# A change to a kernel

A Trainium2 kernel in raw Bass. Each change is traced through the code before it is run; then its result is given, and at the end why.

## The inputs

From the reference program:

~~~python
D_MODEL = 1024
BATCH = 1
SEQ = 128
DEPTH = 2
DEC_BATCH = 1
DEC_SEQ = 512
PAST_LEN = 256
GRID_W = 64
HEAD_DIM = 64
MIX_WIDTH = D_MODEL
GROUP_WIDTH = MIX_WIDTH // 4
GROUP_HEADS = GROUP_WIDTH // HEAD_DIM
GLA_HEADS = GROUP_HEADS
GLA_LOWRANK = 16
GLA_TAU = 16.0
GLA_CHUNK = 64
SWA_HEADS = GROUP_HEADS
SWA_KV_HEADS = 2
SWA_WINDOW = 128
SWA_BLOCK = 128
NA_HEADS = GROUP_HEADS
NA_KH = 8
NA_KW = 16
GDN_HEADS = GROUP_HEADS
GDN_CONV = 3
GDN_CHUNK = 64
D_FF = 2816
N_EXPERTS = 8
TOP_K = 2
D_FF_EXPERT = 1024
N_DENSE = (DEPTH + 1) // 2
N_MOE = DEPTH // 2
ROPE_BASE = 10000.0
CTX_BLOCK = 128
EPS = 1e-6
NEG_INF = -1e30
SWA_KV_WIDTH = SWA_KV_HEADS * HEAD_DIM
IN_SPLITS = [GROUP_WIDTH] * 4 + [GLA_LOWRANK] * 2 + [GROUP_WIDTH, SWA_KV_WIDTH, SWA_KV_WIDTH] + [GROUP_WIDTH] * 3 + [GROUP_WIDTH] * 4 + [GDN_HEADS] * 4
IN_COLS = sum(IN_SPLITS)
kernel_name = 'hybrid_parallel_heads_diffusion_step'
~~~

The reference program's inputs, by name, type and shape:

~~~text
x_prompt: float32 [1, 128, 1024]
x_sample: float32 [1, 512, 1024]
cache_swa_k: float32 [1, 2, 2, 256, 64]
cache_swa_v: float32 [1, 2, 2, 256, 64]
cache_na_k: float32 [1, 2, 4, 256, 64]
cache_na_v: float32 [1, 2, 4, 256, 64]
state_gla: float32 [1, 2, 2, 4, 64, 64]
state_gdn: float32 [1, 2, 2, 4, 64, 64]
c: float32 [1, 1024]
c_ctx: float32 [1024]
w_mod: float32 [2, 1024, 6144]
b_mod: float32 [2, 6144]
norm1_g: float32 [2, 1024]
norm2_g: float32 [2, 1024]
w_in: float32 [2, 1024, 3376]
w_out: float32 [2, 1024, 1024]
gla_wup: float32 [2, 2, 16, 256]
gla_bup: float32 [2, 2, 256]
gla_onorm: float32 [2, 64]
swa_qnorm: float32 [2, 64]
swa_knorm: float32 [2, 64]
swa_sink: float32 [2, 4]
na_qnorm: float32 [2, 64]
na_knorm: float32 [2, 64]
na_rpb: float32 [2, 4, 15, 31]
gdn_conv: float32 [2, 3, 768]
gdn_alog: float32 [2, 2, 4]
gdn_dtbias: float32 [2, 2, 4]
gdn_onorm: float32 [2, 64]
ffn_w1: float32 [1, 1024, 2816]
ffn_w3: float32 [1, 1024, 2816]
ffn_w2: float32 [1, 2816, 1024]
moe_router: float32 [1, 1024, 8]
moe_w1: float32 [1, 8, 1024, 1024]
moe_w3: float32 [1, 8, 1024, 1024]
moe_w2: float32 [1, 8, 1024, 1024]
~~~

## The kernel

This version passes the check below. Parts that the changes do not touch are left out, as marked.

~~~python
from contextlib import ExitStack
import numpy as np
import concourse.bass as bass
from concourse import mybir
F32 = mybir.dt.float32
BF16 = mybir.dt.bfloat16
F16 = mybir.dt.float16
ALU = mybir.AluOpType
ACT = mybir.ActivationFunctionType
AX = mybir.AxisListType
P = 128
D = 1024
KT = D // P
NP_TOK, NS_TOK = 128, 512
T = NP_TOK + NS_TOK
# ... lines 16 to 18 left out
L = 64
# ... lines 20 to 25 left out
SLOT = KT * WCOL
# ... lines 27 to 31 left out
CAP = 128
# ... lines 33 to 37 left out
AQ, AK, AV, AR, SQ, SK, NQ, NK, DQ, DK, DV, DR, SMALL = 0, 2, 4, 6, 8, 10, 11, 13, 15, 17, 19, 21, 23
NBLK = 24
R_BETA, R_DEC = 32, (64, 96)
C_N1, C_N2, C_BMOD, C_BUP, C_AON, C_SQN, C_SKN, C_SINK, C_NQN, C_NKN, C_CONV, C_ALOG, C_DTB, C_DON, C_EPS, C_ONE, \
    C_ZERO = 0, 8, 16, 64, 68, 69, 70, 71, 75, 76, 77, 95, 96, 97, 98, 99, 100
NPAR = 101
OA, OB, OC, OD = 0, 2, 4, 6
def build(nc, A):
    with ExitStack() as ctx:
        def sb(name, shape, dt=F32):
            return ctx.enter_context(nc.sbuf_tensor(name, shape, dt))
        def sem(name):
            return ctx.enter_context(nc.semaphore(name))
        xT = sb("xT", [P, KT, T])
        hT = sb("hT", [P, KT, T])
        pj = sb("pj", [P, NBLK, T])
# ... lines 54 to 63 left out
        incl = sb("incl", [P, 2, 2, L], BF16)
# ... lines 65 to 80 left out
        before = sb("before", [P, P], BF16)
        tokid = sb("tokid", [P, 5], F16)
        block_expert = sb("block_expert", [P, BLOCKS], mybir.dt.int32)
        ps = ctx.enter_context(nc.psum_tensor("ps", [P, 8 * 512], F32))
# ... lines 85 to 88 left out
        rpb = pj[:, 0:8, :].rearrange("p a b -> p (a b)")[:, 0:4 * 16 * L].rearrange(
# ... lines 90 to 92 left out
        def pair(n):
            return ps[:, (n % 4) * 1024:(n % 4) * 1024 + T]
        def bank(n, w=512):
            return ps[:, n * 512:n * 512 + w]
        def halves(region, n):
            return region.bitcast(F16)[:, 0:n], region.bitcast(F16)[:, n:2 * n]
        def split_slot(phase, n):
            at = (wk[:, 0:SLOT], wk[:, SLOT:2 * SLOT], scr[:, 0:SLOT], scr[:, SLOT:2 * SLOT])
            return halves(at[n % (4 if phase == "ffn" else 2)], SLOT)
        def split_h(phase):
            region = pj[:, 16:24, :].rearrange("p a b -> p (a b)") if phase == "ffn" else scr
# ... lines 104 to 122 left out
        names = """front_sq front_sum front_r decay_ready decay_read decay_in decay_ln blocks_ready ht_ready
# ... lines 124 to 130 left out
            f_free f_exp hid_ready out_stored states_out new_kv cache_in attn_done gdn_cols gdn_cols_in gdn_cols_ex gdn_mm gdn_el gdn_cp""".split()
        S = {n: sem(n) for n in names}
# ... lines 133 to 189 left out
        def split_hi(act, phase, n, shift=0, hshift=0):
            act.wait_ge(w_loaded[n % NSLOT], shift * 16 + 16 * uses(n))
            nc.scalar.mul(split_slot(phase, n)[0], ring[:, n % NSLOT, :], W_SCALE).then_inc(S["w_high"], 1)
            n_hi["act"] += 1
        def split_lo(dve, phase, n, shift=0, hshift=0):
            n_hi["dve"] += 1
            dve.wait_ge(S["w_high"], hshift + n_hi["dve"])
            nc.vector.scalar_tensor_tensor(split_slot(phase, n)[1], ring[:, n % NSLOT, :], W_SCALE,
                                           split_slot(phase, n)[0], ALU.mult, ALU.subtract).then_inc(w_used, 1)
# ... lines 199 to 202 left out
        def split_dve(dve, phase):
            hi, lo = split_h(phase)
            for a in range(0, KT, 4):
                n_h["dve"] += 1
                dve.wait_ge(S["h_high"], n_h["dve"])
                nc.vector.tensor_tensor(lo[:, a:a + 4, :], hT[:, a:a + 4, :], hi[:, a:a + 4, :], ALU.subtract)
# ... lines 209 to 224 left out
        def mod_pe(pe, l):
            pe.wait_ge(S["c_padded"], l + 1)
            for j in range(N_MOD):
                pe.wait_ge(w_loaded[(base_mod[l] + j) % NSLOT], 16 * uses(base_mod[l] + j))
                w = slot3(base_mod[l] + j)
                for k in range(KT):
                    mm = nc.tensor.matmul(ps[0:MROW, 0:WCOL], padded[:, k, PAD - 2 * j:PAD - 2 * j + MROW], w[:, k, :],
# ... lines 232 to 237 left out
            for m in range(2):
                nc.tensor.matmul(ps[:, 512 + MROW * m:512 + MROW * (m + 1)], mrows[:, m * P:(m + 1) * P],
# ... lines 240 to 242 left out
        def mod_dve(dve, l):
# ... lines 244 to 248 left out
            nc.vector.tensor_copy(mrows, ps[0:MROW, 0:WCOL])
            meet("dve", dve)
            meet("dve", dve)
            for m in range(2):
                nc.vector.tensor_tensor(mod[:, m::2, :],
                                        ps[:, 512 + MROW * m:512 + MROW * (m + 1)].rearrange("p (j s) -> p j s", s=2),
                                        par[:, l, C_BMOD + m:C_BMOD + 48:2].unsqueeze(2).to_broadcast([P, N_MOD, 2]),
# ... lines 256 to 259 left out
            for w, c in ((0, C_N1), (1, C_N2)):
                nc.vector.scalar_tensor_tensor(s1[:, w], mod[:, 24 * w + 8:24 * w + 16, :], 1.0,
                                               par[:, l, c:c + 8].unsqueeze(2).to_broadcast([P, 8, 2]),
                                               ALU.add, ALU.mult)
            meet("dve", dve)
        def mod_act(act, l):
            for _ in range(4):
                meet("act", act)
        rstd = wk[:, 2 * SLOT:2 * SLOT + T]
        def norm_dve(dve, call, early):
# ... lines 270 to 276 left out
            for k in range(0, KT + 2, 2):
                if k < KT:
                    nc.vector.tensor_tensor(hT[:, k:k + 2, :], xT[:, k:k + 2, :],
                                            rstd.unsqueeze(1).to_broadcast([P, 2, T]), ALU.mult).then_inc(S["normed_v"], 1)
# ... lines 281 to 338 left out
        def in_evac(who, eng, l):
# ... lines 340 to 349 left out
            for j in range(0 if who == "dve" else 1, N_PROD, 2):
                eng.wait_ge(S["prod_ready"], l * N_PROD + j + 1)
                src = pair(j) if j < NBLK else pair(j)[:, 0:V_COLS]
                dst = pj[:, j, :] if j < NBLK else vtok[:, j - NBLK, :]
                if who == "dve":
                    nc.vector.tensor_scalar(dst, src, 1.0 / W_SCALE, None, ALU.mult).then_inc(S["prod_free_v"], 1)
                else:
                    nc.scalar.mul(dst, src, 1.0 / W_SCALE).then_inc(S["prod_free_a"], 1)
# ... lines 358 to 390 left out
        def front_dve(dve, l):
            nc.vector.memset(hT[:, OA:OA + 2, :], 0.0)
            nc.vector.memset(hT[:, OD:OD + 2, :], 0.0)
            for n, (x, nb) in enumerate(((SQ, 3), (NQ, 4))):
                at = 3 * n * T
                nc.vector.tensor_tensor(wk[:, at:at + nb * T].rearrange("p (b t) -> p b t", b=nb), pj[:, x:x + nb, :],
                                        pj[:, x:x + nb, :], ALU.mult).then_inc(S["front_sq"], 1)
# ... lines 398 to 403 left out
            nc.vector.scalar_tensor_tensor(decay_z, scr[:, 0:4 * T], 2.0, decay_z, ALU.mult,
                                           ALU.subtract).then_inc(S["decay_in"], 1)
            dve.wait_ge(S["front_r"], 2 * l + 1)
            for b in range(3):
                g = par[:, l, C_SQN:C_SQN + 1] if b < 2 else par[:, l, C_SKN:C_SKN + 1]
                x = pj[:, SQ + b, :]
# ... lines 410 to 412 left out
            nc.vector.tensor_tensor(decay_z, scr[:, 0:4 * T], decay_z, ALU.subtract)
# ... lines 414 to 417 left out
            for b in range(4):
                g = par[:, l, C_NQN:C_NQN + 1] if b < 2 else par[:, l, C_NKN:C_NKN + 1]
                x = pj[:, NQ + b, :]
# ... lines 421 to 424 left out
            x = pj[:, SQ:SQ + 3, NP_TOK:T]
            r = wk[:, 0:3 * NS_TOK].rearrange("p (b t) -> p b t", b=3)
            nc.vector.tensor_tensor(r, ps[:, 0:3 * 512].rearrange("p (b t) -> p b t", b=3),
                                    cossin[:, 1, :].unsqueeze(1).to_broadcast([P, 3, NS_TOK]), ALU.mult)
            nc.vector.tensor_tensor(x, x, cossin[:, 0, :].unsqueeze(1).to_broadcast([P, 3, NS_TOK]), ALU.mult)
# ... lines 430 to 432 left out
        def front_pe(pe, l):
            for j in range(4):
                for a, b in PIECES:
                    mm = nc.tensor.matmul(pair(j)[:, a:b], wup[:, l, j, :], pj[0:32, SMALL, a:b], start=True, stop=True)
# ... lines 437 to 449 left out
            for b in range(3):
                mm = nc.tensor.matmul(bank(b), rot[:, :], pj[:, SQ + b, NP_TOK:T], start=True, stop=True)
# ... lines 452 to 481 left out
        spare = pj[:, 0:8, :].rearrange("p a b -> p (a b)")[:, 4 * 16 * L:4 * 16 * L + 2 * 256].rearrange(
# ... lines 483 to 487 left out
        def pd(d, b, j=0):
            o = (4 * d + b) * 512 + P * j
            return ps[:, o:o + P].rearrange("p (g c) -> p g c", g=2)
        def wd(i, d):
            return buf(i)[:, P * d:P * d + P]
        def fd(d, b, j=0, n=1):
            o = (4 * d + b) * 512 + P * j
            return ps[:, o:o + P * n]
# ... lines 496 to 507 left out
        def gla_front_dve(dve, l, s, it, i, ahead):
            for d, t in enumerate(chunks(i, s, ahead)):
                q, k, v = (pj[:, b:b + 2, bass.ds(t, L)] for b in (AQ, AK, AV))
                last = L - 1 if d == 0 else 0
                decay = cols[:, 4 + 2 * d:6 + 2 * d].unsqueeze(2)
# ... lines 513 to 518 left out
                nc.vector.tensor_tensor(w4(A_KE)[:, d], w4(A_KI)[:, d], decay.to_broadcast([P, 2, L]),
# ... lines 520 to 525 left out
        def gla_dve(dve, l, s, it, i, front):
            ts = chunks(i, s)
            for d in range(2):
                dve.wait_ge(S["gla_prod"][d], it + 1)
                nc.vector.tensor_tensor(w4(A_AM)[:, d], pd(d, 0), incl[:, d], ALU.mult)
# ... lines 531 to 535 left out
            for d, t in enumerate(ts):
# ... lines 537 to 539 left out
                nc.vector.tensor_tensor(st, st, cols[:, 2 * d:2 * d + 2].unsqueeze(2).to_broadcast([P, 2, L]), ALU.mult)
# ... lines 541 to 543 left out
        def waited(pe, out):
            nc.tensor.matmul(out, incl[:].rearrange("p d g c -> p (d g c)")[:, 0:P], incl[:, 0, 0, :],
                             start=True, stop=True)
        def corner(d, b):
            o = (4 * d + b) * 512 + 448
            return ps[:, o:o + L]
# ... lines 550 to 571 left out
        def loop_pipelined(eng, l, front, step):
            for s, (_, n) in enumerate(STEPS):
# ... lines 574 to 590 left out
        def scan_out_dve(dve, l, ob, gate, gain):
            meet("dve", dve)
            x = hT[:, ob:ob + 2, :]
            gt = pj[:, gate:gate + 2, :]
# ... lines 595 to 606 left out
        def scan_out_act(act, l, gate):
            meet("act", act)
            sigmoid(act, l, wk[:, 2 * T:4 * T], pj[:, gate:gate + 2, :].rearrange("p b t -> p (b t)")).then_inc(
# ... lines 610 to 613 left out
        CONV_E = ((wk[:, 6 * T:8 * T], pj[:, 5:7, :].rearrange("p b t -> p (b t)")) * 2)[0:3]
        def row(n):
            return pj[:, n, :]
        def conv_dve(dve, l):
            z = row(0)
            nc.vector.tensor_scalar(z, pj[:, SMALL, :], par[:, l, C_DTB:C_DTB + 1], None, ALU.add)
# ... lines 620 to 622 left out
            nc.vector.tensor_tensor(row(1), row(1), z, ALU.subtract).then_inc(S["row_in"], 1)
            def conv(q):
                for b in (2 * q, 2 * q + 1):
                    nc.vector.tensor_scalar(tmp(b), pj[:, DQ + b, :], tap(b, 1), None, ALU.mult)
                dve.drain()
                for b in (2 * q, 2 * q + 1):
                    for a, e in STREAMS:
                        nc.vector.scalar_tensor_tensor(tmp(b)[:, a + 1:e], pj[:, DQ + b, a:e - 1], tap(b, 0),
                                                       tmp(b)[:, a + 1:e], ALU.mult, ALU.add)
                dve.drain()
                for b in (2 * q, 2 * q + 1):
                    for a, e in STREAMS:
                        nc.vector.scalar_tensor_tensor(tmp(b)[:, a:e - 1], pj[:, DQ + b, a + 1:e], tap(b, 2),
# ... lines 636 to 639 left out
            def silu(q):
                dve.wait_ge(S["conv_exp"], 3 * l + q + 1)
                x, y = pj[:, DQ + 2 * q:DQ + 2 * q + 2, :], wk[:, 2 * q * T:(2 * q + 2) * T]
# ... lines 643 to 650 left out
                for j in range(0, 4, 2):
                    nc.vector.tensor_copy(scan[:, 4 - 4 * n + j, :], pair(j)).then_inc(S["spread_free_v"], 1)
            conv(0)
            conv(1)
            dve.wait_ge(S["row_exp"], l + 1)
            nc.vector.scalar_tensor_tensor(z, z, 0.0, row(1), ALU.max, ALU.add)
            dve.drain()
            nc.vector.tensor_scalar(z, z, row(3)[:, 0:1], -1.0, ALU.mult, ALU.mult)
            dve.drain()
            scan_chunks(row(4), z, 0, 64, 96)
            scan_chunks(row(4), z, 1, 96, 128)
            dve.drain().then_inc(S["row_scanned"], 1)
            silu(0)
            spread(0)
            conv(2)
            silu(1)
            spread(1)
            cols_dve(dve, l)
            for q in range(2):
                dve.wait_ge(S["conv_r"], 2 * l + q + 1)
                for b in (2 * q, 2 * q + 1):
                    x = pj[:, DQ + b, :]
                    nc.vector.scalar_tensor_tensor(x, x, L ** -0.5 if q == 0 else 1.0, tmp(b), ALU.mult, ALU.mult)
                if q == 0:
                    silu(2)
            meet("dve", dve)
        def conv_pe(pe, l):
            for n, (r, rows_, src) in enumerate(((R_BETA, 8, row(2)), (None, 4, row(4)))):
                pe.wait_ge(S["row_exp" if n == 0 else "row_scanned"], l + 1)
                if n:
                    pe.wait_ge(S["spread_free_v"], 4 * l + 2)
                    pe.wait_ge(S["spread_free_a"], 4 * l + 2)
                for j in range(4):
                    r0 = R_DEC[j // 2] if r is None else r
                    for a, b in PIECES:
                        mm = nc.tensor.matmul(pair(j)[:, a:b], sel[r0:r0 + rows_, j, :], src[r0:r0 + rows_, a:b],
                                              start=True, stop=True)
                mm.then_inc(S["spread_ready"], 1)
            pe.wait_ge(S["spread_free_v"], 4 * l + 4)
            pe.wait_ge(S["spread_free_a"], 4 * l + 4)
            cols_pe(pe, l)
            for q in range(2):
                if q:
                    pe.wait_ge(S["gdn_cols_in"], l + 1)
                pe.wait_ge(S["conv_sq"], 2 * l + q + 1)
                for b in (2 * q, 2 * q + 1):
                    for p0, p1 in PIECES:
                        mm = nc.tensor.matmul(pair(b)[:, p0:p1], blk[:, :], tmp(b)[:, p0:p1], start=True, stop=True)
                mm.then_inc(S["conv_sum"], 1)
            meet("pe", pe)
        def conv_act(act, l):
            zero, one = par[:, l, C_ZERO:C_ZERO + 1], par[:, l, C_ONE:C_ONE + 1]
            def spread(n):
                act.wait_ge(S["spread_ready"], 2 * l + n + 1)
                for j in range(1, 4, 2):
                    nc.scalar.copy(scan[:, 4 - 4 * n + j, :], pair(j)).then_inc(S["spread_free_a"], 1)
            act.wait_ge(S["row_in"], l + 1)
            nc.scalar.activation(row(1), row(1), ACT.Exp, bias=zero)
            nc.scalar.activation(row(3)[:, 0:1], par[:, l, C_ALOG:C_ALOG + 1], ACT.Exp, bias=zero, scale=1.0)
            sigmoid(act, l, row(2), pj[:, SMALL, :])
            nc.scalar.activation(row(1), row(1), ACT.Ln, bias=one, scale=1.0)
            act.drain().then_inc(S["row_exp"], 1)
            for q in range(3):
                act.wait_ge(S["conv_ready"], 3 * l + q + 1)
                if q == 2:
                    act.wait_ge(S["conv_sq"], 2 * l + 1)
                sigmoid(act, l, CONV_E[q], wk[:, 2 * q * T:(2 * q + 2) * T]).then_inc(S["conv_exp"], 1)
                if q == 1:
                    spread(0)
            spread(1)
            cols_act(act, l)
            for q in range(2):
                act.wait_ge(S["conv_sum"], 2 * l + q + 1)
                for b in (2 * q, 2 * q + 1):
                    nc.scalar.activation(tmp(b), pair(b), ACT.Ln, bias=par[:, l, C_EPS:C_EPS + 1], scale=1.0)
                act.drain()
                r = wk[:, 2 * q * T:(2 * q + 2) * T]
                nc.scalar.activation(r, r, ACT.Exp, bias=zero, scale=-0.5).then_inc(S["conv_r"], 1)
            meet("act", act)
        WAVES = ((0, 0, 0), (1, 2, 8), (1, 4, 6), (1, 6, 4), (1, 8, 2))
# ... lines 731 to 737 stand in the diff
        def interleave(early, late):
            n, at = 0, {}
            for w in range(NW + 1):
                for i in range(8):
                    for wave, names in ((w - 1, late[i]), (w, early[i])):
                        if 0 <= wave < NW:
                            for name in names:
                                n += 1
                                at[wave, name] = n
            return at
        PE_AT = interleave([(x,) for x in EARLY], [(x,) for x in LATE])
        DVE_AT, ACT_AT = interleave(DVE_EARLY, DVE_LATE), interleave(ACT_EARLY, ACT_LATE)
        def gdn_wait(eng, kind, l, w, name):
            at = {"gdn_mm": PE_AT, "gdn_el": DVE_AT, "gdn_cp": ACT_AT}[kind]
            eng.wait_ge(S[kind], l * len(at) + at[w, name])
        pjf = pj[:, 0:8, :].rearrange("p a b -> p (a b)")
        csb = pj[:, 7, 0:80]
        c_gc, c_end, c_last, c_beta, c_egc, c_kec, c_gl, c_egb = (pj[:, 7, 80 + 40 * j:120 + 40 * j] for j in range(8))
# ... lines 756 to 768 stand in the diff
            return x[:, 256 * d:256 * d + 256].rearrange("p (g c) -> p g c", g=2)
        def gdir4(x, d):
            return x[:, 256 * d:256 * d + 256].rearrange("p (g n c) -> p g n c", g=2, n=2)
        def gtok(w, d):
            a = WAVES[w][1 + d]
            return slice(a * L, a * L + 2 * L)
        def gchunk(w, d, m):
            a = WAVES[w][1 + d] + m
            return slice(a * L, a * L + L)
        def gcols(c, w, d):
            a = WAVES[w][1 + d]
            return c.rearrange("p (a e) -> p e a", e=4)[:, 2 * d:2 * d + 2, a:a + 2].unsqueeze(3).to_broadcast([P, 2, 2, L])
        def gcol(c, w, d, g, m):
            j = 4 * (WAVES[w][1 + d] + m) + 2 * d + g
            return c[:, j:j + 1]
        def gunits():
            for d in range(2):
                for g in range(2):
                    for m in range(2):
                        for p in range(2):
                            yield d, g, m, 4 * d + 2 * g + m, slice(64 * p, 64 * p + 64)
        def alternate(x, v, which):
            return x.rearrange("p (n two s) -> p n two s", two=2, s=2 ** v)[:, :, which, :]
        def blocks_of(x, v):
            return x.rearrange("p (n s) -> p n s", s=2 ** v)
        def cols_pe(pe, l):
            for a in range(10):
                at = slice(a * L, a * L + L)
                for p in range(2):
                    out = ps[64 * p:64 * p + 64, 7 * 512 + 128 + 8 * a:7 * 512 + 136 + 8 * a]
                    decays = ident[64:P, 64:P].rearrange("p (d x) -> p d x", d=2)[:, :, p:p + 3:2]
                    nc.tensor.matmul(out[:, 0:4].rearrange("p (d g) -> p d g", d=2), row(4)[64:P, at], decays,
                                     start=True, stop=True)
                    mm = nc.tensor.matmul(out[:, 4:8], row(2)[:, at], ident[:, R_BETA + p:R_BETA + p + 7:2],
                                          start=True, stop=True)
            mm.then_inc(S["gdn_cols"], 1)
        def cols_dve(dve, l):
            tt = nc.vector.tensor_tensor
            dve.wait_ge(S["gdn_cols"], l + 1)
            nc.vector.tensor_copy(csb, ps[:, 7 * 512 + 128:7 * 512 + 208])
            tt(eye, incl[:, 0, 0], incl[:, 1, 0], ALU.mult)
            dve.wait_ge(S["spread_free_a"], 4 * l + 4)
            last = c_last.rearrange("p (a e) -> p e a", e=4)
            nc.vector.tensor_copy(last[:, 0:2], scan[:, 0:2, L - 1::L])
            nc.vector.tensor_copy(last[:, 2:4], scan[:, 2:4, 0::L])
            dve.drain()
            cs = csb.rearrange("p (a e) -> p a e", e=8)
            nc.vector.tensor_copy(c_gc.rearrange("p (a e) -> p a e", e=4), cs[:, :, 0:4])
            nc.vector.tensor_copy(c_beta.rearrange("p (a e) -> p a e", e=4), cs[:, :, 4:8])
            tt(c_end.rearrange("p (a e) -> p a e", e=4), c_last.rearrange("p (a e) -> p a e", e=4), cs[:, :, 0:4], ALU.subtract)
            dve.drain().then_inc(S["gdn_cols_in"], 1)
        def cols_act(act, l):
            act.wait_ge(S["gdn_cols_in"], l + 1)
            nc.scalar.activation(pj[:, 7, 240:360], pj[:, 7, 80:200], ACT.Exp,
                                 bias=par[:, l, C_ZERO:C_ZERO + 1]).then_inc(S["gdn_cols_ex"], 1)
        def cols_end_dve(dve, l):
# ... lines 825 to 851 stand in the diff
                    if v < 5:
                        nc.tensor.matmul(blocks_of(gbank(w, 1)[h, c], v), xt, alternate(us, v, d), start=True, stop=True)
                    c = slice(256 + 32 * u, 256 + 32 * u + 32)
                    mm = nc.tensor.matmul(blocks_of(gbank(w, 1)[h, c], v), us, alternate(xt, v, 1 - d),
                                          start=True, stop=True)
            elif x == "W":
                gdn_wait(pe, "gdn_el", l, w, "x5")
                for d, g, m, u, h in gunits():
                    c = 2 * L * (u % 4)
                    mm = nc.tensor.matmul(gbank(w, 2 + d)[h, c:c + 2 * L], gunit(w, G_XT, u)[h],
                                          gbuf(w, G_KB, 1024)[h, 2 * L * u:2 * L * u + 2 * L], start=True, stop=True)
            elif x == "NQ":
# ... lines 864 to 871 stand in the diff
                    gdn_wait(pe, "gdn_cp", l, w, "nm")
                    gdn_wait(pe, "gdn_el", l, w, "qn")
                    if w:
                        gdn_wait(pe, "gdn_el", l, w - 1, "s1")
                else:
                    gdn_wait(pe, "gdn_el", l, w, "s0")
                s = WAVES[w][0]
                for d, g, m, u, h in gunits():
                    if m != (n if d == 0 else 1 - n):
                        continue
# ... lines 882 to 890 stand in the diff
            x = (LATE if late else EARLY)[i]
            if x == "P":
                if w >= 2:
                    gdn_wait(act, "gdn_mm", l, w - 2, "C1")
                for d in range(2):
                    for g in range(2):
                        for m in range(2):
                            nc.scalar.activation(gunit(w, G_E, 4 * d + 2 * g + m), scan[:, 2 * d + g, gchunk(w, d, m)],
                                                 ACT.Relu, bias=gcol(c_gc, w, d, g, m), scale=-1.0)
                for d in range(2):
                    nc.scalar.activation(gdir(gbuf(w, G_QD), d), scan[:, 2 * d:2 * d + 2, gtok(w, d)], ACT.Exp, bias=zero)
                act.drain()
                nc.scalar.activation(gbuf(w, G_E), gbuf(w, G_E), ACT.Exp, bias=zero, scale=-1.0).then_inc(S["gdn_cp"], 1)
            elif x[0] == "U" and x != "U0":
                gdn_wait(act, "gdn_mm", l, w, x)
                nc.scalar.copy(gbuf(w, G_US), gbank(w, 0)).then_inc(S["gdn_cp"], 1)
            elif x == "W":
                gdn_wait(act, "gdn_mm", l, w, "W")
# ... lines 909 to 915 stand in the diff
                      gbuf(w, G_AT).rearrange("p (d u c) -> p d u c", d=2, u=4),
                      lvl[:, v, :, 0, :].unsqueeze(2).to_broadcast([P, 2, 4, L]), ALU.mult)
        def gdn_dve(dve, l, w, i, late):
            tt = nc.vector.tensor_tensor
            x = (LATE if late else EARLY)[i]
            ident8 = eye.unsqueeze(1).to_broadcast([P, 8, L])
            def g8(n):
                return gbuf(w, n).rearrange("p (u c) -> p u c", u=8)
            if x == "P":
                gdn_wait(dve, "gdn_cp", l, w, "ex")
                for d in range(2):
# ... lines 927 to 935 stand in the diff
            elif x == "U0":
                gdn_wait(dve, "gdn_mm", l, w, "U0")
                tt(g8(G_X), ident8, gbank(w, 0).rearrange("p (u c) -> p u c", u=8), ALU.subtract).then_inc(S["gdn_el"], 1)
            elif x[0] == "U":
                v = int(x[1])
                if v == 1:
# ... lines 942 to 954 stand in the diff
                        ins = tt(kb[:, d, 1], gdir4(gbank(w, 2), d), gcols(c_egb, w, d), ALU.mult)
# ... lines 956 to 966 stand in the diff
            elif x[0] == "X":
                v = int(x[1])
                gdn_wait(dve, "gdn_mm", l, w, x)
                for d in range(2):
                    half = slice(256 * d, 256 * d + 256)
                    if v < 5:
                        y = alternate(gbuf(w, G_X)[:, half], v, d)
                        tt(y, y, blocks_of(gbank(w, 1)[:, 128 * d:128 * d + 128], v), ALU.subtract)
                    y = alternate(gbuf(w, G_XT)[:, half], v, 1 - d)
                    ins = tt(y, y, blocks_of(gbank(w, 1)[:, 256 + 128 * d:384 + 128 * d], v), ALU.subtract)
# ... lines 977 to 983 stand in the diff
                dve.drain()
                s = WAVES[w][0]
                for d in range(2):
                    m = n if d == 0 else 1 - n
                    for g in range(2):
                        st, c = st_d[s][:, d, g], L * (2 * d + g)
                        nc.vector.scalar_tensor_tensor(st, st, gcol(c_gl, w, d, g, m), gbank(w, 2)[:, c:c + L],
                                                       ALU.mult, ALU.add)
                    o = hT[:, OD:OD + 2, gchunk(w, d, m)]
                    ins = tt(o, o, gbank(w, 3)[:, 2 * L * d:2 * L * d + 2 * L].rearrange("p (g c) -> p g c", g=2), ALU.add)
                ins.then_inc(S["gdn_el"], 1)
        def gdn_all_pe(pe, l):
            for w in range(NW + 1):
                for i in range(8):
                    if w > 0:
                        gdn_pe(pe, l, w - 1, LATE[i])
                    if w < NW:
                        gdn_pe(pe, l, w, EARLY[i])
        def gdn_all_act(act, l):
            for w in range(NW + 1):
                for i in range(8):
                    if w > 0:
                        gdn_act(act, l, w - 1, i, True)
                    if w < NW:
                        gdn_act(act, l, w, i, False)
        def gdn_all_dve(dve, l):
            cols_end_dve(dve, l)
            dve.drain()
            for w in range(NW + 1):
                for i in range(8):
                    if w > 0:
                        gdn_dve(dve, l, w - 1, i, True)
                    if w < NW:
                        gdn_dve(dve, l, w, i, False)
        def attn_units():
            for t in range(5):
                for kind in "BC":
                    for h in range(4):
                        if kind == "B":
                            p, q, k, o, c, vc = h // 2, SQ + h % 2, SK, OB + h % 2, 0, L * (h // 2)
                            loc = [0] if t == 0 else list(range(max(1, t - 1), min(4, t + 1) + 1))
                        else:
                            p, q, k, o, c, vc = h % 2, NQ + h // 2, NK + h // 2, OC + h // 2, 1 + h // 2, P + L * h
                            loc = [0] if t == 0 else [1, 2, 3, 4]
                        yield dict(t=t, kind=kind, h=h, hs=slice(64 * p, 64 * p + 64), q=q, k=k, o=o, c=c, vc=vc,
                                   loc=loc, ctx=0 if t == 0 else 2, nl=P * len(loc), n=P * len(loc) + (PAST if t else 0))
        UN = list(attn_units())
        NU = len(UN)
        def lbuf(u):
            return wk[:, (u % 3) * 800:(u % 3) * 800 + 800]
        def ptbuf(u):
            return wk[:, 2400 + (u % 2) * 768:2400 + (u % 2) * 768 + 768]
        def attn_scores(pe, u, base):
            x = UN[u]
            if u >= 2:
                pe.wait_ge(S["lg_ready"], base + u - 1)
            q = pj[x["hs"], x["q"], x["t"] * P:(x["t"] + 1) * P]
            b = 2 * (u % 2)
            mm = nc.tensor.matmul(bank(b)[:, 0:x["nl"]], q,
                                  pj[x["hs"], x["k"], x["loc"][0] * P:(x["loc"][-1] + 1) * P], start=True, stop=True)
            if x["ctx"]:
                mm = nc.tensor.matmul(bank(b + 1)[:, 0:PAST], q, ck[x["hs"], x["c"], :], start=True, stop=True)
            mm.then_inc(S["sc_ready"], 1)
        def attn_pv(pe, u, base):
            x = UN[u]
            pe.wait_ge(S["pt_copied"], base + u + 1)
            if u >= 2:
                pe.wait_ge(S["pv_free"], base + u - 1)
            vs = [vtok[:, t, x["vc"]:x["vc"] + L] for t in x["loc"]] + [cv[:, j, x["vc"]:x["vc"] + L]
                                                                       for j in range(x["ctx"])]
            for j, v in enumerate(vs):
                mm = nc.tensor.matmul(bank(6 + u % 2)[x["hs"], 0:P], v, ptbuf(u)[:, j * P:(j + 1) * P],
                                      start=(j == 0), stop=(j == len(vs) - 1))
            mm.then_inc(S["pv_ready"], 1)
        def attn_pe(pe, l):
            base = l * NU
            pe.wait_ge(S["cache_in"], 80 * (l + 1))
            attn_scores(pe, 0, base)
            attn_scores(pe, 1, base)
            for u in range(NU):
# ... lines 1064 to 1068 left out
                for j in range(UN[u]["n"] // P):
                    mm = nc.tensor.transpose(ps[:, 4 * 512 + j * P:4 * 512 + (j + 1) * P],
# ... lines 1071 to 1076 left out
        def attn_dve(dve, l):
# ... lines 1078 to 1080 left out
            nc.vector.tensor_tensor(r3, r3, nmask[:, 0, :].unsqueeze(1).to_broadcast([P, 64, L]), ALU.mult)
            dve.drain()
            nc.vector.tensor_tensor(r3, r3, nmask[:, 1, :].unsqueeze(1).to_broadcast([P, 64, L]), ALU.add)
            dve.drain()
            def logits(u):
# ... lines 1086 to 1092 left out
                elif x["kind"] == "B":
# ... lines 1094 to 1127 left out
        def attn_act(act, l):
# ... lines 1129 to 1134 left out
            for u in range(NU + 1):
# ... lines 1136 to 1141 left out
                if u > 0:
# ... lines 1143 to 1147 left out
                    nc.scalar.copy(ptbuf(v)[:, 0:n], ps[:, 4 * 512:4 * 512 + n]).then_inc(S["pt_copied"], 1)
# ... lines 1149 to 1173 left out
        def residual(d, src, g):
            for s, (a, b) in enumerate(STREAMS):
                ins = nc.vector.scalar_tensor_tensor(xT[:, d, a:b], src[:, a:b], mod[:, g + d, s:s + 1],
                                                     xT[:, d, a:b], ALU.mult, ALU.add)
            return ins
# ... lines 1179 to 1187 left out
        flat = pj[:, :, :].rearrange("p a b -> p (a b)")
# ... lines 1189 to 1216 left out
        def msplit(n):
            at = (wk[:, 0:SLOT], wk[:, SLOT:2 * SLOT], scr[:, 0:SLOT], scr[:, SLOT:2 * SLOT], flat[:, 0:SLOT],
                  flat[:, 12288:12288 + SLOT])
            return halves(at[n % NRING], SLOT)
# ... lines 1221 to 1229 left out
        def router_pe(pe):
            for t in range(5):
                for k in range(KT):
                    mm = nc.tensor.matmul(ps[:, t * NE:(t + 1) * NE], hT[:, k, t * P:(t + 1) * P], rt[:, k, :],
                                          start=(k == 0), stop=(k == KT - 1))
            mm.then_inc(S["rt_logits"], 1)
            for g in range(10):
                if g == 7:
                    pe.wait_ge(S["rt_chosen"], 1)
                    for t in range(6):
                        for u in range(min(t + 1, 5)):
                            mm = nc.tensor.matmul(ps[:, t * NE:(t + 1) * NE], before32 if u == t else ones[:, :],
# ... lines 1242 to 1261 left out
        def router_dve(dve):
            tt, ts = nc.vector.tensor_tensor, nc.vector.tensor_scalar
            one = ones[:, 0:1].to_broadcast([P, CAP])
# ... lines 1265 to 1267 left out
            nc.vector.tensor_copy(wk[:, 0:5 * NE], ps[:, 0:5 * NE])
            dve.drain()
            nc.vector.tensor_reduce(att[:, 0:5], lg3, AX.X, ALU.max)
            for t in range(5):
                le = lg3[:, t].unsqueeze(2).to_broadcast([P, NE, NE])
                lf = lg3[:, t].unsqueeze(1).to_broadcast([P, NE, NE])
                tt(cmp[:, t], lf, le, ALU.is_gt)
                tt(ceq[:, t], lf, le, ALU.is_equal)
            dve.drain()
            tt(lg3, lg3, att[:, 0:5].unsqueeze(2).to_broadcast([P, 5, NE]), ALU.subtract).then_inc(S["rt_shift"], 1)
            for t in range(5):
                tt(ceq[:, t], ceq[:, t], tri[:, :, :], ALU.mult)
            dve.drain()
            tt(wk[:, 256:576], wk[:, 256:576], wk[:, 640:960], ALU.add)
# ... lines 1282 to 1290 left out
            count = ps[:, 5 * NE:6 * NE]
            ts(blocks, count, 0.5, None, ALU.is_gt)
            for j in range(1, -(-T // CAP)):
                ts(t0, count, CAP * j + 0.5, None, ALU.is_gt)
                dve.drain()
                tt(blocks, blocks, t0, ALU.add)
                dve.drain()
            c = cmp[:, 0]
            tt(c, blocks.unsqueeze(1).to_broadcast([P, NE, NE]), tri[:, :, :], ALU.mult)
# ... lines 1300 to 1302 left out
            tt(end, base, blocks, ALU.add)
            dve.drain()
            tt(cb, end.unsqueeze(1).to_broadcast([P, BLOCKS, NE]),
               count_up[:, 0:BLOCKS].unsqueeze(2).to_broadcast([P, BLOCKS, NE]), ALU.is_le)
# ... lines 1307 to 1313 left out
            for t in range(5):
                nc.vector.scalar_tensor_tensor(at_e[:, t * NE:(t + 1) * NE], base, float(CAP), ps[:, t * NE:(t + 1) * NE],
                                               ALU.mult, ALU.add)
            dve.drain()
            for c in range(2):
                tt(picked[c], nth[c], at_e, ALU.mult)
# ... lines 1320 to 1328 left out
            tt(wk[:, 64:64 + 5 * NE], wk[:, 64:64 + 5 * NE], chosen, ALU.mult)
            dve.drain()
            nc.vector.tensor_reduce(att[:, 5:10], ge3, AX.X, ALU.add)
            for c in range(2):
                tt(picked[2 + c], nth[c], wk[:, 64:64 + 5 * NE], ALU.mult)
# ... lines 1334 to 1338 left out
            for c in range(2):
                tt(gates[:, 5 * c:5 * c + 5], gates[:, 5 * c:5 * c + 5], att[:, 5:10], ALU.mult)
            dve.drain().then_inc(S["slots_ready"], 1)
        def onehot_dve(dve, b):
            if b >= 1:
                dve.wait_ge(S["tab_mm"], b)
            for j in range(10):
                ins = nc.vector.tensor_scalar(onehot[:, j, :], count_up, float(CAP * b), slot_f[:, j:j + 1], ALU.add, ALU.is_equal)
            ins.then_inc(S["oh_ready"], 1)
# ... lines 1348 to 1371 left out
        def x_dve(dve, b):
            for g in range(2):
                dve.wait_ge(S["xg_high"], 2 * b + g + 1)
                at = slice(4 * g, 4 * g + 4)
                nc.vector.tensor_tensor(xg[1][:, at, :].rearrange("p k s -> p (k s)"), bank(2 + g),
                                        xg[0][:, at, :].rearrange("p k s -> p (k s)"), ALU.subtract).then_inc(S["xg_low"], 1)
# ... lines 1378 to 1390 left out
        def extra_act(act, b):
# ... lines 1392 to 1395 left out
            if b > 10:
                s, half = (b - 11) // 2, (b - 11) % 2
                for j in range(4):
                    ins = nc.scalar.activation(diag[:, j, :], ident[:, :], ACT.Identity, bias=par[:, 1, C_ZERO:C_ZERO + 1],
                                               scale=mod[:, 40 + 4 * half + j, s:s + 1])
                ins.then_inc(S["diag_ready"], 1)
# ... lines 1402 to 1413 left out
        def moe_split_act(act, n):
# ... lines 1415 to 1417 left out
            nc.scalar.mul(msplit(n)[0], mring(n), W_SCALE).then_inc(S["m_high"], 1)
        def moe_split_dve(dve, n):
            dve.wait_ge(S["m_high"], n + 1)
            nc.vector.scalar_tensor_tensor(msplit(n)[1], mring(n), W_SCALE, msplit(n)[0], ALU.mult,
                                           ALU.subtract).then_inc(S["m_used"], 1)
# ... lines 1423 to 1530 left out
        def hid_dve(dve, q):
            dve.wait_ge(S["hd_high"], q + 1)
            hi, lo = (x.rearrange("p c s -> p (c s)") for x in hid_buf(q))
            nc.vector.tensor_tensor(lo, bank(6 + q % 2)[:, 0:256], hi, ALU.subtract).then_inc(S["hd_low"], 1)
# ... lines 1535 to 1564 left out
        def act_buf(i):
            return w3k(halves(pj[:, 8 + 2 * (i % 2):10 + 2 * (i % 2), :].rearrange("p a b -> p (a b)"), 2 * T), 2)
# ... lines 1567 to 1593 left out
        def up_act(act, item, q0):
            for c in range(2):
# ... lines 1596 to 1599 left out
                sigmoid(act, 0, pj[:, 12 + c, :], pair(q), 1.0 / W_SCALE).then_inc(S["f_exp"], 1)
        def up_dve(dve, item, q0):
            hi, lo = act_buf(item)
            for c in range(2):
                e = pj[:, 12 + c, :]
# ... lines 1605 to 1615 left out
                nc.vector.tensor_tensor(lo[:, c, :], e, hi[:, c, :], ALU.subtract).then_inc(S["hid_ready"], 1)
# ... lines 1617 to 1659 left out
        def moe_sp(sp):
# ... lines 1661 to 1666 left out
            for n, x in enumerate(MSEQ):
# ... lines 1668 to 1674 left out
                elif n == NSLOT:
# ... lines 1676 to 1683 left out
        def _(sp):
# ... lines 1685 to 1695 left out
            consts = [(ident, "ident"), (ones, "ones"), (blk, "blk"), (rot, "rot"), (sel, "sel"),
                      (cmask, "cmask"), (incl, "incl"), (lvl, "lvl"), (swamask, "swamask"), (nmask, "nmask"),
# ... lines 1698 to 1725 left out
        def _(pool):
            for l in range(DEPTH):
# ... lines 1728 to 1737 left out
                pool.dma_start(A["new_k"][l], pj[:, SK, 0:NP_TOK]).then_inc(S["states_out"], 16)
                pool.dma_start(A["new_nk"][l], pj[:, NK:NK + 2, 0:NP_TOK]).then_inc(S["states_out"], 16)
# ... lines 1740 to 1745 left out
        def _(pe):
# ... lines 1747 to 1770 left out
        def _(act):
# ... lines 1772 to 1799 left out
        def _(dve):
# ... lines 1801 to 1844 left out
def constants():
# ... lines 1846 to 1869 left out
    c["incl"] = np.broadcast_to(inc[:, :, None, :], (P, 2, 2, L))
# ... lines 1871 to 1956 left out
BITS = ("cmask", "incl", "lvl", "tri", "before")
# ... lines 1958 to 1982 left out
~~~

## The check

Each version is built for the chip and then run in the instruction-level simulator with its race detector on. The run must end, and the outputs must be finite and agree with the reference within bounds. A version can fail by a data race, a semaphore race, a deadlock, NaN or inf, wrong values, a read of memory that it has not written, or a refusal by the build. The simulator fills memory that was never written with NaN and refuses most reads of bytes that still belong to an earlier tile.

## Change 1, to the kernel above

~~~diff
--- before.py
+++ after.py
@@ -731,7 +731,7 @@
         NW = len(WAVES)
         EARLY = ("P", "U0", "U1", "X1", "U2", "X2", "U3", "X3")
         LATE = ("U4", "X4", "U5", "X5", "W", "NQ", "C0", "C1")
-        DVE_EARLY = (("lv0", "lv1"), ("x0",), ("qk",), ("x1",), ("kb",), ("x2",), ("ke",), ("x3",))
+        DVE_EARLY = (("lv0", "qk", "lv1"), ("x0",), (), ("x1",), ("kb",), ("x2",), ("ke",), ("x3",))
         DVE_LATE = (("lv5",), ("x4",), ("qd",), ("x5",), (), ("qn",), ("s0",), ("s1",))
         ACT_EARLY = (("ex",), (), ("us1",), (), ("us2",), (), ("us3",), ())
         ACT_LATE = (("us4",), (), ("us5",), (), ("wk",), ("nm",), (), ())
@@ -756,13 +756,19 @@
         eye = pj[:, 7, 400:400 + L]
         wave_b = [work[:, :, :].rearrange("p a b -> p (a b)"), hT[:, OB:OB + 4, :].rearrange("p a b -> p (a b)")]
         wave_a = ring[:, :, :].rearrange("p a b -> p (a b)")
-        (G_E, G_QD, G_AT, G_LV0, G_LV1, G_X, G_XT, G_US, G_W, _, G_KB, _, G_QK, G_KE, G_N) = range(15)
+        (G_E, G_QD, G_AT, G_LV0, G_LV1, G_X, G_XT, G_US, G_W, _, G_KB, _, G_KQ, _, G_N) = range(15)
         def gbuf(w, n, size=512):
             if w % 2 == 0:
                 return wave_a[:, 512 * n:512 * n + size]
             return wave_b[0][:, 512 * n:512 * n + size] if n < 10 else wave_b[1][:, 512 * (n - 10):512 * (n - 10) + size]
         def gunit(w, n, u):
             return gbuf(w, n)[:, L * u:L * u + L]
+        def gke(w, u):
+            return gbuf(w, G_KQ, 1024)[:, 2 * L * u:2 * L * u + L]
+        def gqk(w, u):
+            return gbuf(w, G_KQ, 1024)[:, 2 * L * u + L:2 * L * u + 2 * L]
+        def gpairs(w, n):
+            return ps[:, 4 * (w % 2) * 512:(4 * (w % 2) + 2) * 512].rearrange("p (u k c) -> p u k c", k=2, c=L)[:, :, n]
         def gbank(w, n):
             return bank(4 * (w % 2) + n)
         def gdir(x, d):
@@ -825,27 +831,26 @@
             dve.wait_ge(S["gdn_cols_ex"], l + 1)
             nc.vector.tensor_tensor(c_egb, c_egc, c_beta, ALU.mult)
         def gdn_pe(pe, l, w, x):
-            K, Q, V = ((lambda h, g, at, r=r: pj[h, r + g, at]) for r in (DK, DQ, DV))
+            K, V = ((lambda h, g, at, r=r: pj[h, r + g, at]) for r in (DK, DV))
             if x == "P":
                 if w >= 2:
                     gdn_wait(pe, "gdn_el", l, w - 2, "s1")
                 for d, g, m, u, h in gunits():
                     at, c = gchunk(w, d, m), slice(L * u, L * u + L)
-                    nc.tensor.matmul(gbank(w, 0)[h, c], K(h, g, at), K(h, g, at), start=True, stop=True)
-                    nc.tensor.matmul(gbank(w, 1)[h, c], K(h, g, at), Q(h, g, at), start=True, stop=True)
+                    qk = 2 * L * (u % 4)
+                    nc.tensor.matmul(gbank(w, d)[h, qk:qk + 2 * L].rearrange("p (k c) -> p k c", k=2), K(h, g, at),
+                                     pj[h, DQ + g:DK + g + 1:2, at], start=True, stop=True)
                     nc.tensor.matmul(gbank(w, 2)[h, c], K(h, g, at), ident[h, h], start=True, stop=True)
                     mm = nc.tensor.matmul(gbank(w, 3)[h, c], V(h, g, at), ident[h, h], start=True, stop=True)
             elif x[0] == "U":
                 v = int(x[1])
-                gdn_wait(pe, "gdn_el", l, w, "lv0" if v == 0 else f"x{v - 1}")
+                gdn_wait(pe, "gdn_el", l, w, "qk" if v == 0 else f"x{v - 1}")
                 for d, g, m, u, h in gunits():
                     mm = nc.tensor.matmul(gbank(w, 0)[h, L * u:L * u + L], gunit(w, (G_LV0, G_LV1)[v % 2], u)[h],
                                           ident[h, h] if v == 0 else gunit(w, G_X, u)[h], start=True, stop=True)
             elif x[0] == "X":
                 v = int(x[1])
                 gdn_wait(pe, "gdn_cp", l, w, f"us{v}")
-                if v == 1:
-                    gdn_wait(pe, "gdn_el", l, w, "qk")
                 for d, g, m, u, h in gunits():
                     us, xt = gunit(w, G_US, u)[h], gunit(w, G_XT, u)[h]
                     c = slice(32 * u, 32 * u + 32)
@@ -864,8 +869,9 @@
                 gdn_wait(pe, "gdn_cp", l, w, "wk")
                 for d, g, m, u, h in gunits():
                     wk_ = gbuf(w, G_W, 1024)[h, 2 * L * u + L:2 * L * u + 2 * L]
-                    nc.tensor.matmul(gbank(w, 0)[h, L * u:L * u + L], wk_, gunit(w, G_KE, u)[h], start=True, stop=True)
-                    mm = nc.tensor.matmul(gbank(w, 1)[h, L * u:L * u + L], wk_, gunit(w, G_QK, u)[h], start=True, stop=True)
+                    qk = 2 * L * (u % 4)
+                    mm = nc.tensor.matmul(gbank(w, d)[h, qk:qk + 2 * L], wk_,
+                                          gbuf(w, G_KQ, 1024)[h, 2 * L * u:2 * L * u + 2 * L], start=True, stop=True)
             else:
                 n = int(x[1])
                 if n == 0:
@@ -882,9 +888,9 @@
                     c = slice(L * (2 * d + g), L * (2 * d + g) + L)
                     st, wv_ = st_d[s][h, d, g], gbuf(w, G_W, 1024)[h, 2 * L * u:2 * L * u + L]
                     nc.tensor.matmul(gbank(w, 2)[h, c], gunit(w, G_N, u)[h], st, start=True, stop=False)
-                    nc.tensor.matmul(gbank(w, 2)[h, c], gunit(w, G_KE, u)[h], wv_, start=False, stop=True)
+                    nc.tensor.matmul(gbank(w, 2)[h, c], gke(w, u)[h], wv_, start=False, stop=True)
                     nc.tensor.matmul(gbank(w, 3)[h, c], st, gunit(w, G_QD, u)[h], start=True, stop=False)
-                    mm = nc.tensor.matmul(gbank(w, 3)[h, c], wv_, gunit(w, G_QK, u)[h], start=False, stop=True)
+                    mm = nc.tensor.matmul(gbank(w, 3)[h, c], wv_, gqk(w, u)[h], start=False, stop=True)
             mm.then_inc(S["gdn_mm"], 1)
         def gdn_act(act, l, w, i, late):
             zero = par[:, l, C_ZERO:C_ZERO + 1]
@@ -909,7 +915,7 @@
                 nc.scalar.copy(gbuf(w, G_W, 1024), ps[:, (4 * (w % 2) + 2) * 512:(4 * (w % 2) + 4) * 512]).then_inc(S["gdn_cp"], 1)
             elif x == "NQ":
                 gdn_wait(act, "gdn_mm", l, w, "NQ")
-                nc.scalar.mul(gbuf(w, G_N), gbank(w, 0), -1.0).then_inc(S["gdn_cp"], 1)
+                nc.scalar.mul(gbuf(w, G_N).rearrange("p (u c) -> p u c", u=8), gpairs(w, 0), -1.0).then_inc(S["gdn_cp"], 1)
         def level(w, v):
             tt = nc.vector.tensor_tensor
             return tt(gbuf(w, (G_LV0, G_LV1)[v % 2]).rearrange("p (d u c) -> p d u c", d=2, u=4),
@@ -927,9 +933,14 @@
                     tt(gdir(gbuf(w, G_AT), d), scan[:, 4 + 2 * d:6 + 2 * d, gtok(w, d)], gdir(gbuf(w, G_E), d), ALU.mult)
                 dve.drain()
                 gdn_wait(dve, "gdn_mm", l, w, "P")
-                tt(gbuf(w, G_AT), gbank(w, 0), gbuf(w, G_AT), ALU.mult)
+                tt(g8(G_AT), gpairs(w, 1), g8(G_AT), ALU.mult)
                 dve.drain()
                 level(w, 0).then_inc(S["gdn_el"], 1)
+                e4 = gbuf(w, G_E).rearrange("p (d u c) -> p d u c", d=2, u=4)
+                tt(e4, e4, incl[:, :, 0, :].unsqueeze(2).to_broadcast([P, 2, 4, L]), ALU.mult)
+                dve.drain()
+                tt(gbuf(w, G_KQ, 1024).rearrange("p (u k c) -> p u k c", k=2, c=L)[:, :, 1], gpairs(w, 0), g8(G_E),
+                   ALU.mult).then_inc(S["gdn_el"], 1)
                 level(w, 1)
                 dve.drain()
                 tt(g8(G_XT), ident8, g8(G_LV0), ALU.subtract).then_inc(S["gdn_el"], 1)
@@ -942,13 +953,7 @@
                     gdn_wait(dve, "gdn_el", l, w, "lv1")
                 if v < 5:
                     ins = level(w, v + 1)
-                if v == 1:
-                    tt(gbuf(w, G_QK).rearrange("p (d u c) -> p d u c", d=2, u=4),
-                       gbank(w, 1).rearrange("p (d u c) -> p d u c", d=2, u=4),
-                       incl[:, :, 0, :].unsqueeze(2).to_broadcast([P, 2, 4, L]), ALU.mult)
-                    dve.drain()
-                    tt(gbuf(w, G_QK), gbuf(w, G_QK), gbuf(w, G_E), ALU.mult).then_inc(S["gdn_el"], 1)
-                elif v == 2:
+                if v == 2:
                     kb = gbuf(w, G_KB, 1024).rearrange("p (d g n k c) -> p d k g n c", d=2, g=2, n=2, k=2)
                     for d in range(2):
                         tt(kb[:, d, 0], gdir4(gbank(w, 3), d), gcols(c_beta, w, d), ALU.mult)
@@ -956,11 +961,12 @@
                     ins.then_inc(S["gdn_el"], 1)
                 elif v == 3:
                     for d in range(2):
-                        ins = tt(gdir4(gbuf(w, G_KE), d), gdir4(gbank(w, 2), d), gcols(c_kec, w, d), ALU.mult)
+                        ke = gbuf(w, G_KQ, 1024).rearrange("p (d g n k c) -> p d k g n c", d=2, g=2, n=2, k=2)
+                        ins = tt(ke[:, d, 0], gdir4(gbank(w, 2), d), gcols(c_kec, w, d), ALU.mult)
                     ins.then_inc(S["gdn_el"], 1)
                 elif v == 4:
                     ins.then_inc(S["gdn_el"], 1)
-                else:
+                elif v == 5:
                     for d in range(2):
                         ins = tt(gdir(gbuf(w, G_QD), d), gdir(gbuf(w, G_QD), d), pj[:, DQ:DQ + 2, gtok(w, d)], ALU.mult)
                     ins.then_inc(S["gdn_el"], 1)
@@ -977,7 +983,7 @@
                 ins.then_inc(S["gdn_el"], 1)
             elif x == "NQ":
                 gdn_wait(dve, "gdn_mm", l, w, "NQ")
-                tt(gbuf(w, G_QD), gbuf(w, G_QD), gbank(w, 1), ALU.subtract).then_inc(S["gdn_el"], 1)
+                tt(g8(G_QD), g8(G_QD), gpairs(w, 1), ALU.subtract).then_inc(S["gdn_el"], 1)
             elif x[0] == "C":
                 n = int(x[1])
                 gdn_wait(dve, "gdn_mm", l, w, x)
~~~

### Trace

1. Inventory, in the diff's order.
- `DVE_EARLY`: `qk` moves from index 2 to between `lv0` and `lv1`; index 2 becomes empty.
- Buffers: `G_KQ` takes slots 12 and 13 (1024 columns). New helpers are `gke`, `gqk` and `gpairs` (two banks).
- PE "P": one matmul with an N=128 moving operand writes bank `d`. U0 waits on `qk`; the wait in X1 goes.
- PE "NQ": one 128-wide matmul per unit. PE "C": operand names change.
- ACT "NQ": reads `gpairs(w, 0)`.
- DVE "P": AT from `gpairs(w, 1)`, then E masked in place, then QK. DVE U1 loses its QK block; U3 writes KE interleaved; `else` becomes `elif v == 5`.
- DVE "NQ": reads `gpairs(w, 1)`.

2. Do the increments still match the table? DVE "P" now posts `level(w, 0)`, then the QK product, then the XT subtract, matching `("lv0", "qk", "lv1")`. U0 posts x0. U1 posts nothing, matching `()`. For w=0 the values are lv0=1, qk=2, lv1=3, x0=4, x1=5, kb=6, x2=7, ke=8, x3=9. In a middle trip (w=1), index 0 has late lv5 of wave 0 first, then lv0, qk, lv1 of wave 1, as `gdn_all_dve` calls late before early. At w=NW only late names remain. The number of names is unchanged, so `l * len(at)` holds for layer 1.

3. What does v=1 do under the new branches? It runs `ins = level(w, 2)` without an increment. The old `else` would have caught v=1 once its branch was gone; `elif v == 5` prevents a false `qd` increment. U4 still takes its own branch.

4. Is `level(w, 2)` complete before PE U2 reads LV0? U2 waits for `x1`, posted by a later Vector instruction. The Trainium skill's PSUM page calls the VectorE queue strict FIFO. The two `kb` halves also stand behind one increment on the last, so this form is not new. The old LV0 reader on PE, U0, was waited for before x0, and the XT subtract is covered by the wait on `lv1`.

5. PE "P" operands. `DQ + g:DK + g + 1:2` is 15:18:2 for g=0, rows 15 and 17, and 16:19:2 for g=1, rows 16 and 18. So k=0 is Q and k=1 is K, with K stationary. The moving shape is [64, 2, 64], 128 columns. The output for u=0 is bank 0 columns 0:128; u=3, 384:512; u=4 (d=1), bank 1 columns 0:128; u=7, 384:512. No output crosses a bank. `gpairs` divides 1024 columns into u=8, k=2, c=64, so unit u starts at 128u, in bank u//4. This agrees. AT takes n=1 (K with K), QK takes n=0 (K with Q), as before.

6. Is any P result overwritten early? U0 writes bank 0, which now holds KQ data of units 0 to 3. It waits on `qk`, behind both the AT and the QK reads. X1 writes bank 1, and PE passed the same `qk` wait at U0. Removing `gdn_wait(pe, "gdn_el", l, w, "qk")` from X1 loses nothing. XT reaches X1 through us1, U1 and x0, with x0 later than lv1. No cycle arises: `qk` needs only mm P and ACT's ex, both earlier.

7. Masking E in place: who else needs the unmasked E? Its first product into AT is followed by `dve.drain()`, and the printed readers are only AT and QK. ACT finished with `ex` before DVE started, and its next write to this parity waits on C1 of that wave. The next `dve.drain()` separates the E write from its read. Old `(psum * incl) * E` and new `psum * (E * incl)` are equal with a 0/1 mask. The operand `incl[:, :, 0, :].unsqueeze(2)` broadcasts over four units of each d, as in the removed line.

8. Slots: index 12 with size 1024 in `wave_b[1]` is 1024:2048; N is 2048:2560, the end of 4 * 640. In `wave_a`, KQ is 6144:7168 and N starts at 7168. No overlap. QK is written earlier than before. For w=2, the last readers of the slot are PE's C1 of wave 0; DVE's write follows mm P of wave 2, which PE issues after waiting on s1 of wave 0. For waves 0 and 1 it follows mm P. Releases of ring and hT by earlier phases stand in lines left out.

9. KE: `p (d g n k c) -> p d k g n c`, index `[:, d, 0]`, starts unit 4d+2g+n at 128u. `gke` reads 128u:128u+64 and `gqk` 128u+64:128u+128. Both halves exist before NQ: qk early, ke in U3, and PE waits on x5 at W. C0 and C1 read the same.

10. NQ output: the stationary operand is the k half of W. The 128-wide result has the KE product at k=0 and the QK product at k=1. ACT negates `gpairs(w, 0)` into N in unit order; DVE subtracts `gpairs(w, 1)` from `g8(G_QD)`, also in unit order. Accumulation in C is unchanged. Before NQ writes, ACT's us5 read of bank 0 precedes wk, and DVE's x5 read of bank 1 was waited for at W.

11. Are the two NQ readers on separate banks? Formerly ACT read bank 0 and DVE bank 1. Now `gpairs(w, 0)` and `gpairs(w, 1)` each span banks 0 and 1 of the wave, on all partitions. ACT waits on `gdn_mm` NQ and DVE waits on the same value; nothing orders `nm` and `qn`. The bytes are disjoint (columns 128u..+64 against 128u+64..+64) and both are reads. The Trainium skill's PSUM page says that a ScalarE read with a VectorE read of one bank and quadrant collides on the chip, even at disjoint columns. On silicon this is a hazard in every wave. A race in the usual sense needs a write, and here neither reader writes PSUM; the bytes do not even overlap. Whether the check's detector counts two reads is not shown by any printed line.

12. Are there bank conflicts with a write? PE's next write of the same wave after NQ is C0 into banks 2 and 3, behind `nm` and `qn`. P of wave w+2 writes banks 0 and 1 after s1, which follows C1, itself behind both reads. U0 is behind `qk`. Every write against a read is ordered.

13. Weighing: counts, layouts, slot lifetimes and arithmetic close. The one open place, and the riskiest new access, is the pair of unordered reads in NQ. Its write side closes with `gdn_wait(pe, "gdn_cp", l, w, "nm")` and the `qn` wait beside it; the read pair is closed only if the check demands a write for a conflict. The forecast is a narrow pass, with a PSUM bank conflict as the one likely way to fail.

Verdict before the run: it passes the check (chance of passing: 62 in 100).

### Result

The version failed with a data race.

~~~text
PsumBankConflict: PSUM bank conflict (core 0): Activation READ(ps) and the earlier DVE READ(ps) both use PSUM bank 0, partitions 0-31, and nothing orders them: the earlier instruction is DVE instruction #451 and engine Activation is only synchronized with DVE instructions through #445.
Prior Instruction I-22878 : DVE TensorTensor wait:S[gdn_mm]>=19 out=[dt.float32@ring_set+512:[[8192, 128], [1, 512]]] in=[dt.float32@ring_set+512:[[8192, 128], [1, 512]], dt.float32@ps_set+64:[[4096, 128], [128, 8], [1, 64]]] op=AluOpType.subtract  update:S[gdn_el]++1
Current Instruction I-19847 : ACT Activation wait:S[gdn_mm]>=19 out=[dt.float32@ring_set+7168:[[8192, 128], [1, 512]]] in=[dt.float32@ps_set:[[4096, 128], [128, 8], [1, 64]], 0, -1, 0] func=ActivationFunctionType.Identity  update:S[gdn_cp]++1
~~~

## Trying a fix

Step 11 found it. Value 19 of `gdn_mm` is wave 0's NQ: Activation's `gpairs(w, 0)` into `ring_set+7168` (`G_N`) and DVE's `gpairs(w, 1)` into `ring_set+512` (`G_QD`) share bank 0. A repair must order `nm` and `qn`; a DVE wait for `nm` does.

~~~diff
--- before.py
+++ after.py
@@ -984,4 +984,5 @@
             elif x == "NQ":
                 gdn_wait(dve, "gdn_mm", l, w, "NQ")
+                gdn_wait(dve, "gdn_cp", l, w, "nm")
                 tt(g8(G_QD), g8(G_QD), gpairs(w, 1), ALU.subtract).then_inc(S["gdn_el"], 1)
             elif x[0] == "C":
~~~

The DVE read now starts only after Activation has finished reading banks 0 and 1, in every wave. No counts change. Before `nm`, Activation needs PE's NQ and the next wave's `us2`, whose DVE inputs are posted before index 5, so no cycle arises. The other reads of these banks are separated by PE waits. The remaining risk is a later fault hidden by this one, such as the earlier QK write into `hT` in odd waves. Chance of passing: 88 in 100.

The patched version passed the check.

The run confirms that a DVE wait for `nm` ends the reported conflict and brings no deadlock; the patched version was not run on a chip. The patch cures the fault, giving up only the overlap of the two NQ reads. The 128-wide matmuls stay. "A repair must order" is too strong: readers on separate banks would do too. An ACT wait for `qn` before `nm` is another place.

## Why change 1 failed

The deciding rule is on the Trainium skill's PSUM page: ScalarE and VectorE must not access one bank and quadrant at the same time, reads against reads and disjoint columns included. On a chip that raises `PSUM_COLLISION`, and colliding readers mostly get wrong data. Before the change no order was needed, because ACT read `gbank(w, 0)` and DVE read `gbank(w, 1)`.

The trace in hindsight. Step 11 found the exact pair and said "nothing orders `nm` and `qn`". It then weakened the finding with "A race in the usual sense needs a write", and step 13 turned this into a narrow pass. The PSUM page that step 11 cited already counts reads against reads, so the unordered pair should have decided the forecast.

Steps 2, 5, 9 and 10, on the increment counts, the column arithmetic and the operand layout, hold on recount.

To carry over. When a change packs two results that different engines read into the same PSUM banks, check that a semaphore orders ScalarE's read against VectorE's, even for disjoint columns and two pure reads. The rule goes by bank and 32-partition quadrant, not by bytes.
